# A change to a kernel

A Trainium2 kernel in raw Bass. Each change is traced through the code before it is run; then its result is given, and at the end why.

## The inputs

From the reference program:

~~~python
D_MODEL = 1024
BATCH = 1
SEQ = 512
DEPTH = 1
DEC_BATCH = 1
DEC_SEQ = 1024
PAST_LEN = 128
HEAD_DIM = 64
N_Q_A = 8
N_KV_A = 2
GROUP_A = N_Q_A // N_KV_A
N_HEADS_B = 8
WIDTH_A = N_Q_A * HEAD_DIM
WIDTH_B = N_HEADS_B * HEAD_DIM
MIX_WIDTH = WIDTH_A + WIDTH_B
KV_WIDTH_A = N_KV_A * HEAD_DIM
IN_PROJ_WIDTH = WIDTH_A + 2 * KV_WIDTH_A + 3 * WIDTH_B
Q_BLOCK = 128
GRID_W = 64
ROPE_AXIS_DIM = HEAD_DIM // 2
ROPE_THETA = 10000.0
NA_KH = 8
NA_KW = 16
D_FF = 2816
CONV_W = 3
PLE_DIM = 256
EPS = 1e-6
kernel_name = "hymba_gqa_natten_convffn_ple_encoder"
_drawn_inputs = setup_inputs
def setup_inputs(seed: int = 0) -> dict:
    key = jax.random.key(seed)
    ks = jax.random.split(key, 24)
    f32 = jnp.float32
    def nrm(k, shape, scale):
        return jax.random.normal(k, shape, f32) * scale
    def gain(k, shape):
        return 1.0 + 0.05 * jax.random.normal(k, shape, f32)
    return {
        "x_prompt": nrm(ks[0], (BATCH, SEQ, D_MODEL), 1.0),
        "x_sample": nrm(ks[1], (DEC_BATCH, DEC_SEQ, D_MODEL), 1.0),
        "p_prompt": nrm(ks[2], (DEPTH, BATCH, SEQ, PLE_DIM), 1.0),
        "p_sample": nrm(ks[3], (DEPTH, DEC_BATCH, DEC_SEQ, PLE_DIM), 1.0),
        "attn_norm": gain(ks[4], (DEPTH, D_MODEL)),
        "w_in": nrm(ks[5], (DEPTH, D_MODEL, IN_PROJ_WIDTH), D_MODEL ** -0.5),
        "q_norm_a": gain(ks[6], (DEPTH, HEAD_DIM)),
        "k_norm_a": gain(ks[7], (DEPTH, HEAD_DIM)),
        "rpb_b": nrm(ks[8], (DEPTH, N_HEADS_B, 2 * NA_KH - 1, 2 * NA_KW - 1), 0.1),
        "out_norm_a": gain(ks[9], (DEPTH, WIDTH_A)),
        "out_norm_b": gain(ks[10], (DEPTH, WIDTH_B)),
        "w_out": nrm(ks[11], (DEPTH, MIX_WIDTH, D_MODEL), MIX_WIDTH ** -0.5),
        "ffn_norm": gain(ks[12], (DEPTH, D_MODEL)),
        "w_up": nrm(ks[13], (DEPTH, D_MODEL, 2 * D_FF), D_MODEL ** -0.5),
        "conv_w": nrm(ks[14], (DEPTH, CONV_W, 2 * D_FF), CONV_W ** -0.5),
        "conv_b": nrm(ks[15], (DEPTH, 2 * D_FF), 0.02),
        "w_down": nrm(ks[16], (DEPTH, D_FF, D_MODEL), D_FF ** -0.5),
        "ple_norm": gain(ks[17], (DEPTH, D_MODEL)),
        "w_ple_gate": nrm(ks[18], (DEPTH, D_MODEL, D_MODEL), D_MODEL ** -0.5),
        "w_ple": nrm(ks[19], (DEPTH, PLE_DIM, D_MODEL), PLE_DIM ** -0.5),
        "final_norm": gain(ks[20], (D_MODEL,)),
    }
def setup_inputs(seed=0):
    import zlib
    import numpy as np
    out = dict(_drawn_inputs(seed))
    spreads = {}
    factors = {'conv_b': 4.965, 'ple_norm': 21.724}
    for name, (base, spread) in spreads.items():
        noise = np.random.default_rng([zlib.crc32(name.encode()), seed]).standard_normal(out[name].shape)
        drawn = base * np.exp(spread * noise) if base else spread * noise
        out[name] = __import__('jax').numpy.asarray(drawn.astype(out[name].dtype))
    for name, factor in factors.items():
        out[name] = (out[name] * factor).astype(out[name].dtype)
    return out
~~~

## The kernel

This version passes the check below. Parts that the changes do not touch are left out, as marked.

~~~python
from contextlib import ExitStack
import numpy as np
import concourse.bass as bass
from concourse import mybir
F32 = mybir.dt.float32
F32R = mybir.dt.float32r
ALU = mybir.AluOpType
ACT = mybir.ActivationFunctionType
AXX = mybir.AxisListType.X
P = 128
D = 1024
KT = D // P
TP, TS = 512, 1024
T = TP + TS
GT = 512
G = T // GT
DH = 64
# ... lines 18 to 52 left out
RPB_PADDED = (NA_ROWS + TAB_ROWS - 1, NA_COLS + TAB_COLS - 1)
# ... lines 54 to 64 left out
def build(nc, a):
    ctx = ExitStack()
    with ctx:
# ... lines 68 to 100 left out
        NH = c("NH", [KT, T], F32R)
        NL = c("NL", [KT, T], F32R)
# ... lines 103 to 108 left out
        H = c("H", [KT, T])
# ... lines 110 to 187 left out
        RA, RB, EX = over("RA", B0, [4, T], F32), over("RB", B0, [4, T], F32, KT * T * 4), over("EX", WH0, [4, T], F32)
# ... lines 189 to 210 left out
        def cols(g, n=GT):
            return slice(g * n, (g + 1) * n)
# ... lines 213 to 215 left out
        w_hi = sem("w_hi")
        w_lo = sem("w_lo")
        w_done = sem("w_done")
# ... lines 219 to 227 left out
        def load_weight(sp, n, slot, wait=True, row=None):
            if wait:
                at_least(sp, w_lo, n - 1)
            src = a["w"][bass.ds(n if row is None else row, 1)].rearrange("a p n -> p (a n)")
# ... lines 232 to 248 left out
        def split_lo(dve, n, slot):
            dve.wait_ge(w_hi, n + 1)
            nc.vector.tensor_tensor(WL[:, slot, :], raw[:, slot, :], WH[:, slot, :].bitcast(F32),
                                    ALU.subtract).then_inc(w_lo, 1)
# ... lines 253 to 262 left out
        def rms_sums(pe, parts, bank, tail=None):
# ... lines 264 to 278 left out
        def rms_spread(pe, call, b, number, bank, free=None):
            pe.wait_ge(st_r, call)
            if free is not None:
                pe.wait_ge(st_ok, free)
            for j in range(4):
                col = tok_r[:, 4 * b + j:4 * b + j + 1].to_broadcast([P, P])
                mm = nc.tensor.transpose(ps[:, bank, cols(j, P)], col, ident[:, :])
            mm.then_inc(st_bc, 1)
# ... lines 287 to 331 left out
        def s1_sync(sp):
# ... lines 333 to 345 left out
            def store_plain(i, slot):
# ... lines 347 to 350 left out
                else:
                    sp.wait_ge(HALF_LO[slot], 3 * splits_before(i + 1, slot))
                    high, low = (obh, obl) if slot else (oah, oal)
# ... lines 354 to 423 left out
        def s1_tensor(pe):
# ... lines 425 to 434 left out
            def spread(g):
# ... lines 436 to 596 left out
        def s1_vector(dve):
# ... lines 598 to 624 left out
            def rotary(i, g):
# ... lines 626 to 629 left out
                for half in range(2):
                    src, dst = cols(half, DH), cols(1 - half, DH)
# ... lines 632 to 641 left out
            def low_plain(i, slot, g):
# ... lines 643 to 645 left out
                low, whole, high = (x[slot][:, cols(g)] for x in ((oal, obl), (oa, ob), (oah, obh)))
# ... lines 647 to 786 left out
        def load_piece(kind, name, row, s, dst, done):
# ... lines 788 to 790 left out
            for half in range(2):
                src = a[name][bass.ds(row, 1), cols(2 * half + s, DH // 2), :].rearrange("a p n -> p (a n)")
                nc.sync.dma_start(dst[cols(half, DH // 2), :], src).then_inc(done, 16)
        def piece(name, row, s):
            return a[name][bass.ds(row, 1), cols(s, DH), :].rearrange("a p n -> p (a n)")
        def load_both(i, which, s, dst, done):
            src = a["heads"][bass.ds(i * 2 + which, 1), s:s + 1, 0:dst.shape[0], :].rearrange("a b p n -> p (a b n)")
            nc.sync.dma_start(dst, src).then_inc(done, 16)
# ... lines 799 to 843 left out
        def new_values(kind, p, m, after, values_b, mine=range(VBLOCKS)):
# ... lines 845 to 861 left out
        def s2_sync(sp):
            def load_table(i, s):
                if not isinstance(i, int) or i or s:
                    sp.wait_ge(tab[1 - s], i + s)
                    sp.sem_inc(sp_passed, 1)
                row = RPB_PADDED[1]
                for r in range(NA_ROWS):
                    src = bass.AP(tensor=a["rpb_tensor"], offset=(i * 2 + s) * (RPB_PADDED[0] * row) + row * r,
                                  ap=[[1, NA_COLS], [row, TAB_ROWS], [1, TAB_COLS]])
                    nc.sync.dma_start(TR[cols(r, NA_COLS), :, :], src).then_inc(t_ld[s], 16)
# ... lines 872 to 887 left out
            load_masks(0)
            load_table(0, 0)
            with sp.Fori(1, NPAIR_A) as i:
# ... lines 891 to 901 stand in the diff
                sp.sem_inc(sp_passed, 1)
                load_values("B", i)
                for s in range(2):
# ... lines 905 to 908 left out
                    if s == 0:
                        load_table(i, 1)
# ... lines 911 to 1145 left out
        def s2_scalar(act):
# ... lines 1147 to 1149 left out
            def values_b(p, block):
                act.wait_ge(v_rdy, value_fills(p, block) + 1)
                dst, src = value_part(block)
# ... lines 1153 to 1215 left out
            def square(p, g):
                act.wait_ge(o_done, p * 6 + (3 + g + 1 + O_FREE))
                act.wait_ge(o_acc, p * G + g + ACC_FREE_O)
                src = H[:, bass.ds(p, 1), cols(g)].rearrange("p a n -> p (a n)")
# ... lines 1220 to 1347 left out
        aq_ld, d_ld = [sem(f"aq_ld{x}") for x in range(2)], [sem(f"d_ld{x}") for x in range(2)]
        a_hi4, a_lo4, s_sum, s_hi, s_lo, t_sum, prod, u_copy, combo, d_hi, d_lo = (
# ... lines 1350 to 1357 left out
        acc_zero3, pl_rdy, gt_rdy, g_t, g_sig, g_mul, g_up, g_sq, g_acc, y_dve, y_pool, y_act, warmed = (
            sem(x) for x in ("acc_zero3", "pl_rdy", "gt_rdy", "g_t", "g_sig", "g_mul", "g_up", "g_sq", "g_acc", "y_dve", "y_pool", "y_act", "warmed"))
        CALL4, ROW4 = G + 2, G + 6
        CALL5, ROW5 = CALL4 + G, ROW4 + G
# ... lines 1362 to 1400 left out
        def load_quarter(sp, j, q):
            if q in (2, 3):
                sp.wait_ge(aq_ld[q % 2 ^ (q // 2)], quarter_landed(j, 3 - q))
            src = a["wu"][bass.ds((j - 1) * 4 + q, 1)].rearrange("a p n -> p (a n)")
# ... lines 1405 to 1431 left out
        def s3_tensor(pe):
            def spread(n):
# ... lines 1434 to 1503 left out
        def s3_scalar(act):
            act.wait_ge(pv_done, NPAIR * 6)
            for g in range(G):
                act.wait_ge(o_done, NPAIR * 6 - (G - 1 - g) + O_FREE)
                for k in first_order(g)[0 if g else 2:]:
                    nc.scalar.activation(NH[:, k, cols(g)], H[:, k, cols(g)], ACT.Copy).then_inc(oh_hi, 1)
# ... lines 1510 to 1516 left out
            def squares(i, second):
                for g in range(G):
# ... lines 1519 to 1521 left out
                    src = H[:, bass.ds(i * 2 + second, 1), cols(g)].rearrange("p a n -> p (a n)")
                    nc.scalar.activation(sqh[:, (3 * second + g) % 2, :], src, ACT.Square).then_inc(h_sq, 1)
# ... lines 1524 to 1537 left out
            nc.scalar.activation(gate0_h[:], raw[:, 1, :], ACT.Copy).then_inc(w_hi, 1)
# ... lines 1539 to 1542 left out
            def high(g, ks):
                last_out_ready(act, g)
                for k in ks:
                    act.wait_ge(n_n, KT * g + k + 1)
                    nc.scalar.activation(NH[:, k, cols(g)], H[:, k, cols(g)], ACT.Copy).then_inc(n_hi, 1)
# ... lines 1548 to 1568 left out
        def s3_vector(dve):
            dve.wait_ge(pv_done, NPAIR * 6)
            for g in range(G):
                for n, k in enumerate(first_order(g)):
# ... lines 1573 to 1575 left out
                    nc.vector.tensor_tensor(NL[:, k, cols(g)], H[:, k, cols(g)], NH[:, k, cols(g)].bitcast(F32),
                                            ALU.subtract).then_inc(oh_lo, 1)
# ... lines 1578 to 1611 left out
            def first_weights_low():
                split_lo(dve, FF0, 0)
                dve.wait_ge(w_hi, FF0 + 2)
                for half in range(2):
                    low = nc.vector.tensor_tensor(gate0_l[half][:], raw[:, 1, cols(half)], gate0_h[:, cols(half)].bitcast(F32), ALU.subtract)
                    if half:
                        low.then_inc(w_lo, 1)
# ... lines 1619 to 1628 left out
            def low(g, k):
                dve.wait_ge(n_hi, KT * g + k + 1)
                nc.vector.tensor_tensor(NL[:, k, cols(g)], H[:, k, cols(g)], NH[:, k, cols(g)].bitcast(F32),
                                        ALU.subtract).then_inc(n_lo, 1)
# ... lines 1633 to 1654 left out
        HALF = KT // 2
# ... lines 1656 to 1698 left out
        Z_CHUNKS = len(Z_PAIRS)
        Z_TASKS = ["P1", "P2", "P4", "P5", "P6", "P3", "P7"]
        NZ = len(Z_TASKS)
        Z_LAST = Z_CHUNKS * NZ - 1
        Z11, Z12, Z21, Z22 = range(4)
        LOW, TOP = slice(0, HALF), slice(HALF, KT)
        Z_WEIGHT = {"P1": RA[:, Z11], "P2": RA[:, Z12], "P4": RA[:, Z22], "P5": EX[:, 0], "P6": EX[:, 1], "P3": RA[:, Z12], "P7": RA[:, Z21]}
        Z_TOTAL = {"P1": H[:, TOP, cols(1)], "P2": H[:, LOW, cols(0)], "P3": H[:, LOW, cols(1)], "P4": H[:, TOP, cols(0)],
                   "P5": H[:, LOW, cols(2)], "P6": H[:, TOP, cols(2)], "P7": ACC7[:]}
        FACTORS, ALL_PRODUCTS, COMBOS, QUARTERS = 4 * (NJ - 2), products(LAST_J, X_P3), 4 * HALF, 32 * (NJ - 1)
# ... lines 1709 to 1717 left out
        def z_high(idx, side):
            if idx == 0:
                return NH[:, HALF + 2 * side:HALF + 2 * side + 2, cols(0)]
            return ZS[idx % 2][:, 2 * side, 0:z_columns(idx)]
        def z_low(idx, side):
            if idx == 0:
                return NL[:, 2 * side:2 * side + 2, cols(2)]
# ... lines 1725 to 1727 left out
        def z_banks(idx):
            first = 0 if idx % 2 else HALF
            return slice(first, first + HALF)
        def z_made(idx):
            return ALL_PRODUCTS + idx + 1
        def z_by_act(idx):
            return idx < NZ
        def z_evicted(eng, idx, second=True):
            if z_by_act(idx):
                eng.wait_ge(u_copy, copied(LAST_J, C_C11) + idx + 1)
            else:
                eng.wait_ge(combo, combined(LAST_J, B_C12) + idx - NZ + 1 + (idx == Z_LAST and second))
        def z_sum_count(n, name):
            return FACTORS + len(Z_SUMS) * n + Z_SUMS.index(name) + 1
        def z_lo_count(idx, side=1):
            return FACTORS + 2 * idx + side + 1
        def ring_landed(idx):
            slot = idx % len(RING)
            return ring_ld[slot], RING_BASE[slot] + 16 * (idx // len(RING) + 1)
        def last_task(name):
            return (Z_CHUNKS - 1) * NZ + Z_TASKS.index(name)
# ... lines 1749 to 1755 stand in the diff
                nc.sync.dma_start(a["act"][bass.ds(j, 1)].rearrange("a p n -> p (a n)"), ca[:]).then_inc(m_st, 16)
            def store_sums(q, odd):
                for name, t in ((("T3", TB), ("T2", TC), ("T4", TA)) if odd else (("T1", TA),)):
# ... lines 1759 to 1764 left out
            def load_down(j):
                if j == 0:
                    sp.wait_ge(s_lo, z_lo_count(last_task("P4")))
# ... lines 1768 to 1779 stand in the diff
                half, odd = divmod(at, 2)
                src = w_pairs[odd, z_pairs(n), :, cols(half)].rearrange("q p n -> p q n")
                done = {Z11: aq_ld[0], Z12: aq_ld[1], Z21: z_ld, Z22: z_ld}[at]
                nc.sync.dma_start(RA[:, at, 0:Z_PAIRS[n] * GT].rearrange("p (q n) -> p q n", n=GT), src).then_inc(done, 16)
            def load_input_z(idx):
                n, name = idx // NZ, Z_TASKS[idx % NZ]
                if name in ("P1", "P2", "P3"):
                    odd, g = {"P1": (0, 0), "P2": (1, 0), "P3": (1, 1)}[name]
                    src = act_pairs[odd, z_pairs(n), :, cols(g)]
                else:
                    src = a["act_t"][{"P5": 0, "P6": 1, "P7": 2, "P4": 3}[name], z_pairs(n)]
                dst = RING[idx % len(RING)][:, 0:z_columns(idx)].rearrange("p (q n) -> p q n", n=GT)
                nc.sync.dma_start(dst, src.rearrange("q p n -> p q n")).then_inc(ring_landed(idx)[0], 16)
            def load_residual(dst, rows, g, done):
                nc.sync.dma_start(dst, a["hT"][rows, :, cols(g)].rearrange("k p n -> p k n")).then_inc(piece_moved[done], 16)
            for x, q in enumerate(PLAIN_ORDER):
                sp.wait_ge(prod, x + 1)
# ... lines 1797 to 1801 left out
            def tile_loads(j, q, odd):
                sp.wait_ge(prod, products(j, X_A21))
# ... lines 1804 to 1806 left out
                sp.wait_ge(prod, products(j, X_P1))
                load_quarter(sp, j + 1, A11)
                sp.wait_ge(prod, products(j, X_P4))
                load_quarter(sp, j + 1, A22)
                sp.wait_ge(prod, products(j, X_P2))
# ... lines 1812 to 1820 left out
            sp.wait_ge(prod, products(LAST_J, X_P1))
# ... lines 1822 to 1832 left out
            sp.wait_ge(prod, products(LAST_J, X_P3))
            load_input_z(4)
            load_input_z(5)
            sp.wait_ge(s_lo, z_lo_count(0))
            load_input_z(6)
            for idx in range(Z_LAST - 1):
                n, x = divmod(idx, NZ)
                later = n + 1 < Z_CHUNKS
                sp.wait_ge(s_lo, z_lo_count(idx + 2))
# ... lines 1842 to 1848 left out
                for y in ([7, 8] if idx == 0 else [idx + 8]):
                    if y <= Z_LAST:
# ... lines 1851 to 1856 left out
                    load_weights_z(n + 1, Z11)
                if later and x == 3:
                    load_weights_z(n + 1, Z12)
# ... lines 1860 to 1869 stand in the diff
            for j in range(2, NJ):
                load_down(j)
                load_act(j)
# ... lines 1873 to 1881 left out
        def s4_pool(pool):
            pool.sem_inc(combo, 5)
            def weight_sum(j, x):
# ... lines 1885 to 1888 left out
                else:
                    pool.wait_ge(prod, products(j - 1, (X_P5, X_P6, X_P7, X_P3)[x]))
                if x % 2:
                    pool.wait_ge(s_sum, (j - 2) * 4 + (1 if x == 1 else 2))
                one, two, op = [(A_raw[:, A21, :], A_raw[:, A22, :], ALU.add), (S_raw[:, 0, :], A_raw[:, A11, :], ALU.subtract),
                                (A_raw[:, A11, :], A_raw[:, A21, :], ALU.subtract), (A_raw[:, A12, :], S_raw[:, 1, :], ALU.subtract)][x]
# ... lines 1895 to 1903 left out
            for g in range(G):
                for m in range(1, KT):
                    pool.wait_ge(f_sq, KT * g + m + 1)
                    if m == 1:
                        if g == 2:
                            pool.wait_ge(st_mm, CALL5)
# ... lines 1910 to 1914 left out
        def s4_tensor(pe):
# ... lines 1916 to 1934 left out
            for x, q in enumerate(PLAIN_ORDER):
# ... lines 1936 to 1944 left out
                mm.then_inc(prod, 1)
            def product(j, x):
# ... lines 1947 to 1949 left out
                if kind == "s":
                    pe.wait_ge(s_lo, (j - 2) * 4 + (part + 1))
# ... lines 1952 to 1958 left out
                if x == X_P4 and isinstance(j, int) and j == 2:
                    pe.wait_ge(n_lo, NTILE + 4 * HALF)
# ... lines 1961 to 1977 left out
                mm.then_inc(prod, 1)
# ... lines 1979 to 1983 left out
            def factor_product(idx):
                n = idx // NZ
                ah, al, bh, bl = z_high(idx, 0), z_low(idx, 0), z_high(idx, 1), z_low(idx, 1)
                pe.wait_ge(s_lo, z_lo_count(idx))
                for m in range(HALF):
# ... lines 1989 to 2002 left out
                    if m == HALF - 1 or idx == Z_LAST and m == 1:
                        mm.then_inc(prod, 1)
# ... lines 2005 to 2011 left out
            def tile_ready(j):
                pe.wait_ge(w_lo, down_tile(j) + 1)
                pe.wait_ge(d_lo, j + 1)
# ... lines 2015 to 2035 left out
        def s4_scalar(act):
            def sum_high(j, x):
                act.wait_ge(s_sum, (j - 2) * 4 + (x + 1))
                nc.scalar.activation(SH[:, x, :], S_raw[:, x, :], ACT.Copy).then_inc(s_hi, 1)
            def combo_high(n):
                for k in range(HALF):
                    if n > 2:
                        act.wait_ge(prod, PLAIN_ORDER.index(A11) + 1)
                    act.wait_ge(t_sum, T_ORDER.index(n) * HALF + k + 1)
                    nc.scalar.activation(high_combo(n, k), raw_combo(n, k), ACT.Copy).then_inc(n_hi, 1)
            def copy(j, x):
                act.wait_ge(prod, products(j, (X_A22, X_PLAIN, X_P1, X_P2)[x]))
# ... lines 2048 to 2051 left out
                src = ps[:, (7, 6, 0, 0)[x], :]
                dst = (u_g if x == C_GATE else u_a)[:, cols(0 if x < 2 else 1)]
                nc.scalar.activation(dst, src, ACT.Copy).then_inc(u_copy, 1)
            def centre(j, gate):
                if isinstance(j, int) and j < 2:
                    act.wait_ge(u_copy, 1 + gate if j == 0 else 2 + G * (2 - gate))
                else:
                    act.wait_ge(combo, combined(j, B_C21 if gate else B_C12))
                    act.wait_ge(u_copy, copied(j, C_GATE if gate else C_C11))
# ... lines 2061 to 2070 left out
            def plain_copy(x):
                for g in range(G):
                    act.wait_ge(prod, 2 * x + 2)
                    if g == 0:
                        act.wait_ge(tap, 4 + 4 * x)
                    nc.scalar.activation((u_a if x else u_g)[:, cols(g)], ps[:, PLAIN_BANKS["ga"[x]][g], :], ACT.Copy).then_inc(u_copy, 1)
            act.wait_ge(w_done, DOWN0)
            nc.scalar.activation(u_a[:], flat(ps[:, 0:3, :]), ACT.Copy).then_inc(u_copy, 1)
            nc.scalar.activation(u_g[:], flat(ps[:, 3:6, :]), ACT.Copy).then_inc(u_copy, 1)
# ... lines 2080 to 2113 left out
            def factor_high(idx):
                n, name = idx // NZ, Z_TASKS[idx % NZ]
                if idx == 0:
                    act.wait_ge(prod, products(LAST_J, X_P4))
                elif idx == 1:
                    act.wait_ge(prod, products(LAST_J, X_P2))
                else:
                    act.wait_ge(prod, z_made(idx - 2))
                if name in ("P5", "P6", "P3", "P7"):
                    act.wait_ge(s_sum, z_sum_count(n, {"P5": "S1", "P6": "S2", "P3": "S4", "P7": "S3"}[name]))
# ... lines 2124 to 2127 left out
                nc.scalar.activation(z_high(idx, 0), z_raw(idx, 0), ACT.Copy).then_inc(s_hi, 1)
                act.wait_ge(*ring_landed(idx))
                nc.scalar.activation(z_high(idx, 1), z_raw(idx, 1), ACT.Copy).then_inc(s_hi, 1)
            def factor_out(idx):
                name = Z_TASKS[idx]
                act.wait_ge(prod, z_made(idx))
                if name == "P7":
                    act.wait_ge(mul_ok, NJ)
                nc.scalar.activation(Z_TOTAL[name], ps[:, z_banks(idx), :], ACT.Copy, scale=-1.0 if name == "P4" else 1.0).then_inc(u_copy, 1)
            def down_high(j):
                n, s = down_tile(j), j % 2
                act.wait_ge(w_ld[s], landed(n, s))
                act.wait_ge(d_ld[s], act_landed(j, s))
                if j > 1:
                    act.wait_ge(w_done, n - 1)
# ... lines 2143 to 2150 stand in the diff
            copy(LAST_J, C_C11)
            factor_high(1)
            def embed_high(k):
# ... lines 2154 to 2158 left out
                nc.scalar.activation(PH[k][:], rstd_h[:], ACT.Copy).then_inc(p_hi, 1)
            for idx in range(Z_LAST + 1):
                if idx + 2 <= Z_LAST:
# ... lines 2162 to 2168 left out
                if idx == Z_LAST - 4:
                    embed_high(0)
            def rounded(g, half):
                for m in range(HALF * half, HALF * half + HALF):
                    if g < G - 1:
                        act.wait_ge(e_add, KT * g + m + 1)
                    elif m == 0:
                        act.wait_ge(w_done, down_tile(LAST_J) + 1)
                    nc.scalar.activation(NH[:, m, cols(g)], H[:, m, cols(g)], ACT.Copy).then_inc(f_hi, 1)
            def squared(g, ms):
                for m in ms:
                    act.wait_ge(e_add, KT * g + m + 1)
                    used = (KT - 1) * g + (max(m - 2, 1) if m > 1 else m - 1)
                    at_least(act, f_acc, used)
                    nc.scalar.activation(sqe[m % 2][:], H[:, m, cols(g)], ACT.Square).then_inc(f_sq, 1)
            for j in range(NJ):
                down_high(j)
                if j in (5, 6):
                    x = j - 5
                    act.wait_ge(p_ld, 16 * (x + 2))
# ... lines 2189 to 2204 stand in the diff
                    group_std(act, CALL5, 0, SUM_BANK5)
            group_std(act, CALL5, 1, SUM_BANK5)
            for half in range(2):
                rounded(G - 1, half)
        def s4_vector(dve):
            def sum_low(j, x):
# ... lines 2211 to 2213 left out
                nc.vector.tensor_tensor(SL[:, x, :], S_raw[:, x, :], SH[:, x, :].bitcast(F32), ALU.subtract).then_inc(s_lo, 1)
            def combo_low(n):
                for k in range(HALF):
                    dve.wait_ge(n_hi, NTILE + (n - 1) * HALF + k + 1)
                    if n in (1, 2):
                        dve.wait_ge(t_sum, (2 if n == 1 else 3) * HALF + k + 1)
                    nc.vector.tensor_tensor(low_combo(n, k), raw_combo(n, k), high_combo(n, k).bitcast(F32), ALU.subtract).then_inc(n_lo, 1)
            def taps(j, gate, xs):
                src, buf = (u_g, cg) if gate else (u_a, ca)
                f = j + NJ * gate
                t0 = j * 8 + 4 * (1 - gate)
                for x in xs:
                    w, to_, from_ = TAPS[x]
                    if x == 0:
                        dve.wait_ge(c_ok, j * 2 + 2 - gate)
                    if x > 1:
                        dve.wait_ge(tap, t0 + x - 1)
                    nc.vector.scalar_tensor_tensor(buf[:, to_], src[:, from_], convw[:, bass.ds(f, 1), w:w + 1].rearrange("p a b -> p (a b)"),
# ... lines 2232 to 2236 left out
            def input_sums(j, q, odd):
                dve.wait_ge(pr_ok, j + 1)
                if not odd:
# ... lines 2240 to 2243 left out
                    nc.vector.tensor_tensor(TA[:], ca[:, cols(1)], ca[:, cols(0)], ALU.subtract).then_inc(mul_ok, 1)
                    return
                dve.wait_ge(b12_ld, q * 16 + (B12_BASE + 16))
                nc.vector.tensor_tensor(TB[:], ca[:, cols(1)], TB[:], ALU.subtract).then_inc(t_ok, 1)
                dve.wait_ge(mul_ok, j)
                nc.vector.tensor_tensor(TC[:], ca[:, cols(1)], TA[:], ALU.subtract).then_inc(t_ok, 1)
                dve.wait_ge(t_ok, q * 2 + 2)
                dve.wait_ge(t_st, q * 64 + (T_BASE + 16))
                nc.vector.tensor_tensor(TA[:], TC[:], ca[:, cols(0)], ALU.subtract).then_inc(mul_ok, 1)
            def combine(j, x):
                dve.wait_ge(prod, products(j, (X_P6, X_P7, X_P5, X_P4, X_P3)[x]))
# ... lines 2255 to 2262 left out
            def combo_sum(n):
                for k in range(HALF):
                    one, two = {1: (H[:, k, cols(2)], H[:, k, cols(1)]), 3: (H[:, HALF + k, cols(2)], H[:, k, cols(2)]),
                                2: (H[:, HALF + k, cols(2)], raw_combo(1, k)), 4: (H[:, HALF + k, cols(1)], raw_combo(2, k))}[n]
                    if n in (2, 4):
                        dve.wait_ge(t_sum, (T_ORDER.index(n) - 1) * HALF + k + 1)
                    nc.vector.tensor_tensor(raw_combo(n, k), one, two, ALU.subtract).then_inc(t_sum, 1)
# ... lines 2270 to 2313 left out
            def factor_low(idx):
                for side in range(2):
                    dve.wait_ge(s_hi, FACTORS + 2 * idx + side + 1)
                    nc.vector.tensor_tensor(z_low(idx, side), z_raw(idx, side), z_high(idx, side).bitcast(F32), ALU.subtract).then_inc(s_lo, 1)
            def factor_sum(n, name):
                columns = slice(0, Z_PAIRS[n] * GT)
                w11, w12, w21, w22 = (RA[:, x, columns] for x in range(4))
                s1, s2 = (EX[:, x, columns] for x in range(2))
                if name == "S1":
                    dve.wait_ge(z_ld, 32 * (n + 1))
                    if n:
                        dve.wait_ge(s_lo, z_lo_count(NZ * (n - 1) + Z_TASKS.index("P5"), 0))
                        dve.wait_ge(s_sum, z_sum_count(n - 1, "S2"))
                    else:
                        dve.wait_ge(prod, products(LAST_J, X_P3))
                    out, one, two, op = s1, w21, w22, ALU.add
                elif name == "S2":
                    dve.wait_ge(aq_ld[0], QUARTERS + 16 * (n + 1))
                    dve.wait_ge(s_sum, z_sum_count(n, "S1"))
                    if n:
                        dve.wait_ge(s_lo, z_lo_count(NZ * (n - 1) + Z_TASKS.index("P6"), 0))
                    out, one, two, op = s2, s1, w11, ALU.subtract
                elif name == "S4":
                    dve.wait_ge(s_sum, z_sum_count(n, "S2"))
                    dve.wait_ge(s_lo, z_lo_count(NZ * n + Z_TASKS.index("P2"), 0))
                    out, one, two, op = w12, w12, s2, ALU.subtract
                else:
                    out, one, two, op = w21, w11, w21, ALU.subtract
                nc.vector.tensor_tensor(out, one, two, op).then_inc(s_sum, 1)
            def factor_out(idx):
                name = Z_TASKS[idx % NZ]
                for part in range(2 if idx == Z_LAST else 1):
                    rows = slice(2 * part, 2 * part + 2) if idx == Z_LAST else slice(0, HALF)
                    dve.wait_ge(prod, z_made(idx) + part)
# ... lines 2348 to 2350 left out
                    nc.vector.tensor_tensor(out, out, bank, ALU.subtract if name == "P4" else ALU.add).then_inc(combo, 1)
            def down_low(j):
                n, s = down_tile(j), j % 2
# ... lines 2354 to 2362 stand in the diff
            front(LAST_J)
            factor_low(0)
            taps(LAST_J, 1, (0, 1))
# ... lines 2366 to 2369 left out
            for idx in range(Z_LAST + 1):
                n, x = divmod(idx, NZ)
                if idx == Z_LAST:
# ... lines 2373 to 2375 left out
                if idx + 2 <= Z_LAST:
# ... lines 2377 to 2388 left out
                if idx == Z_LAST - 3:
                    embed_low(0)
            def rest(g, m):
                dve.wait_ge(f_hi, KT * g + m + 1)
                nc.vector.tensor_tensor(NL[:, m, cols(g)], H[:, m, cols(g)], NH[:, m, cols(g)].bitcast(F32),
                                        ALU.subtract).then_inc(f_lo, 1)
            def added(m):
                end_ready(dve, m)
                dve.wait_ge(piece_moved[4 + m // HALF], 16 * (G + 3))
# ... lines 2398 to 2400 left out
            P1, P5, P6, P7 = (Z_TOTAL[name] for name in ("P1", "P5", "P6", "P7"))
            ENDS = [(C11, C11, P1, 0, ("P1", "P2")), (C11, C11, RS[:, LOW, cols(0)], 1, 0), (P6, P6, P1, 0, ("P6",)), (P7, P7, P6, 2, ("P7",)),
                    (C21, C21, P7, 3, ("P4",)), (C21, C21, RS[:, TOP, cols(0)], 4, 1), (C12, C12, P6, 2, ("P3",)), (C12, C12, P5, 5, ("P5",)),
                    (C12, C12, RS[:, LOW, cols(1)], 6, 2), (C22, P7, P5, 3, ()), (C22, C22, RS[:, TOP, cols(1)], 7, 3)]
            def corner(k):
# ... lines 2406 to 2408 left out
                if isinstance(needs, int):
                    dve.wait_ge(piece_moved[needs], 16 * (G + 3))
                    nc.vector.tensor_tensor(out, one, two, ALU.add).then_inc(e_add, HALF)
# ... lines 2412 to 2415 left out
            for j in range(1, NJ):
# ... lines 2417 to 2419 left out
                if j in (6, 7):
                    x = j - 6
                    dve.wait_ge(p_hi, x + 2)
                    nc.vector.tensor_tensor(WL[:, x, :], PLE_raw[:, x, :], WH[:, x, :].bitcast(F32), ALU.subtract).then_inc(p_lo, 1)
# ... lines 2424 to 2435 left out
        NQ = KT // 2
        SCALED4 = FF0
        UNITS = [[(s, g) for s in range(2) for g in range(G)]] * (NQ - 1) + [[(s, g) for g in range(G) for s in range(2)]]
# ... lines 2439 to 2460 left out
        def s5_pool(pool):
            pool.wait_ge(st_mm, CALL5 + 2)
# ... lines 2463 to 2466 left out
            for g in range(1, G):
                pool.wait_ge(st_ok, ROW6 + g + 1)
                pool.wait_ge(y_act, KT * (g + 1) - sum(Y_DVE[:g + 1]))
                pool.wait_ge(g_up, 6 * NQ)
# ... lines 2471 to 2473 left out
        def s5_tensor(pe):
            def ple(q, c, ks):
                s, g = divmod(c, G)
                slot = (PLE0 + 3 * q) % 2
                for k in ks:
                    w = cols(2 * s + k, P)
                    mm = three_pass(ps[:, c, :], WH[:, slot, w], WL[:, slot, w], PH[k][:, cols(g)], PL[k][:, cols(g)], k == 0, k == 1)
                if k:
                    mm.then_inc(pl_rdy if c < 5 else w_done, 1)
            def gate(q, x, bank):
                s, g = UNITS[q][x]
                n = PLE0 + 3 * q + 1 + s
                if n == PLE0 + 1:
                    pe.wait_ge(p_lo, 3)
                else:
                    pe.wait_ge(w_lo, n + 1)
                for k in range(KT):
                    if q == 0 and s == 0:
                        pe.wait_ge(f_lo, KT * g + k + 1)
                    mm = project(ps[:, bank, :], n % 2, g, [k], k == 0, k == KT - 1)
                mm.then_inc(gt_rdy if g < G - 1 else w_done, 1)
            pe.wait_ge(p_lo, 2)
            for c in range(5):
                pe.wait_ge(e_add, KT * (G - 1) + c + 3)
                ple(0, c, (0,))
            pe.wait_ge(e_add, KT * (G - 1) + 1)
            pe.wait_ge(f_acc, (KT - 1) * 2)
            group_sums(pe, CALL5, acc_g[:, 1, :], 1, SUM_BANK5)
# ... lines 2502 to 2505 left out
            rms_spread(pe, CALL5, 0, ROW5 + 1, 5)
            gate(0, 0, 7)
            pe.wait_ge(f_acc, (KT - 1) * 3)
            group_sums(pe, CALL5, acc_g[:, 0, :], 2, SUM_BANK5)
            rms_spread(pe, CALL5 + 1, 1, ROW5 + 2, 5, ROW5 + 1)
            pe.wait_ge(st_std, CALL5 + 2)
            gate(0, 1, 6)
            rms_spread(pe, CALL5 + 2, 2, ROW5 + 3, 5, ROW5 + 2)
            for q in range(NQ):
                if q:
                    pe.wait_ge(w_lo, PLE0 + 3 * q + 1)
                    for c in range(6):
# ... lines 2518 to 2528 stand in the diff
                    if q == NQ - 1 and x in (3, 5):
                        g = (x - 3) // 2
                        rms_spread(pe, CALL6 + g, g, ROW6 + g + 1, ROW_BANKS[g])
            pe.wait_ge(g_acc, 6 * NQ)
            group_sums(pe, CALL6, acc_h[:, cols(2)], 2, SUM_BANK)
            rms_spread(pe, CALL6 + 2, 2, ROW6 + 3, ROW_BANKS[2])
        def s5_scalar(act):
            def row5(g):
                act.wait_ge(p_lo, 4)
                rms_row(act, ROW5 + g + 1, 5, rstd_h[:, cols(g)])
            def unit(q, x):
                u_ = 6 * q + x
# ... lines 2541 to 2554 stand in the diff
                    act.wait_ge(warmed, 1)
                    nc.scalar.activation(warm[:], eps[:], ACT.Sqrt).then_inc(warmed, 1)
            row5(0)
            group_std(act, CALL5, 2, SUM_BANK5)
            row5(1)
            for q in range(NQ):
# ... lines 2561 to 2565 left out
                for x in range(6):
# ... lines 2567 to 2569 left out
                    if x == 2 and q < NQ - 1:
                        split_hi(act, n + 3, (n + 1) % 2, None, W_SHIFT)
                    if q == NQ - 1 and x == 2:
                        group_std(act, CALL6, 0, SUM_BANK)
                    if q == NQ - 1 and x == 3:
                        rms_row(act, ROW6 + 1, ROW_BANKS[0], rstd_h[:, cols(0)])
                    if q == NQ - 1 and x in (3, 5):
# ... lines 2577 to 2583 left out
        def s5_vector(dve):
# ... lines 2585 to 2588 left out
            def unit(q, x, early=None, late=None):
                u_ = 6 * q + x
# ... lines 2591 to 2594 left out
                if u_:
                    dve.wait_ge(g_up, u_)
                else:
                    dve.wait_ge(f_acc, (KT - 1) * G)
                nc.vector.tensor_tensor(gate_t[:], bank, rstd_h[:, cols(g)], ALU.mult).then_inc(g_t, 1)
                if early:
# ... lines 2601 to 2607 stand in the diff
                        dve.wait_ge(w_done, PLE0 + 3 * q + 1 + W_SHIFT)
                    else:
                        dve.wait_ge(pl_rdy, 5)
                nc.vector.tensor_tensor(gate_t[:], gate_t[:], ps[:, c, :], ALU.mult).then_inc(g_mul, 1)
                dve.wait_ge(g_mul, u_ + 1)
                h = H[:, 2 * q + s, cols(g)]
                nc.vector.tensor_tensor(h, h, gate_t[:], ALU.add).then_inc(g_up, 1)
# ... lines 2615 to 2621 stand in the diff
            def rest(m):
# ... lines 2623 to 2628 stand in the diff
                    split_lo(dve, n + 1, (n + 1) % 2)
                if q == NQ - 1:
                    split_lo(dve, n + 2, n % 2)
                for x in range(6):
                    if q == 0 and x < G:
                        dve.wait_ge(st_ok, ROW5 + x + 1)
                    if q == NQ - 1 and x == 4:
                        dve.wait_ge(st_ok, ROW6 + 1)
                    if q == NQ - 1 and x == 4:
                        scaled(0, range(2))
                        unit(q, x, (0, [2]), (0, [3]))
                    elif q == NQ - 1 and x == 5:
                        scaled(0, range(4, 7))
# ... lines 2642 to 2651 stand in the diff
                    if q == NQ - 1 and x in (2, 4):
                        group_recip(dve, CALL6, x // 2 - 1)
            dve.wait_ge(st_ok, ROW6 + 2)
# ... lines 2655 to 2728 left out
def layout(x):
# ... lines 2730 to 2751 left out
    for j in range(1, NJ):
        content, gate = up(j, 0), up(j, 1)
# ... lines 2754 to 2769 left out
def program(nc, arrays):
# ... lines 2771 to 2779 left out
    a["heads"] = nc.dram_tensor("heads", ((N_IN - NA_TILES - 1) // 3 * 2, 2, P, T), F32, kind="Internal").ap()
    a["hT"] = nc.dram_tensor("hT", (KT, P, T), F32, kind="Internal").ap()
    a["act"] = nc.dram_tensor("act", (NJ, P, T), F32, kind="Internal").ap()
    a["act_t"] = nc.dram_tensor("act_t", (4, NJ // 2, P, GT), F32, kind="Internal").ap()
# ... lines 2784 to 2796 left out
~~~

## The check

Each version is built for the chip and then run in the instruction-level simulator with its race detector on. The run must end, and the outputs must be finite and agree with the reference within bounds. A version can fail by a data race, a semaphore race, a deadlock, NaN or inf, wrong values, a read of memory that it has not written, or a refusal by the build. The simulator fills memory that was never written with NaN and refuses most reads of bytes that still belong to an earlier tile. The race detector takes semaphore waits and drains, with what follows from them, as order. Queue order serves between TensorE's matmuls and transposes, except in the row-tile case below; on another engine it does not order a compute instruction's write after an earlier compute instruction's read, whatever the distance. It also counts as data races, when nothing orders them, two engines on one PSUM bank and 32-partition quadrant, reads included; two matmuls from different row tiles of one tiling mode into one bank and quadrant; and two Pool instructions in which different Q7 cores both read or both write the same 16 partitions, the cores being counted from each operand's start partition. A wait on an engine's compute instruction covers its earlier compute instructions. Most reads of SBUF or PSUM bytes last written under another tensor's name are refused, padding included.

## Change 1, to the kernel above

~~~diff
--- before.py
+++ after.py
@@ -891,11 +891,11 @@
                 for s in range(2):
                     scored_a(i - 1, s)
                     load_queries("A", i, s)
-            load_table(0, 1)
             scored_a(NPAIR_A - 1, 1)
             load_queries("B", 0, 1)
             load_keys("B", 0, 1)
             load_masks(1)
+            load_table(0, 1)
             with sp.Fori(1, NPAIR_B) as i:
                 load_table(i, 0)
                 sp.wait_ge(v_rdy, value_fills(i + (NPAIR_A - 1), VBLOCKS))
@@ -1749,7 +1749,9 @@
         DOWN_ORDER = [0, 1, 6, 7, 2, 3, 4, 5]
         def down_slots(j):
             s = j % 2
-            return HALF + s, (NH[:, HALF + 2 + s, cols(2)], NH[:, HALF + s, cols(2)]) if j < 2 else (NL[:, HALF + s, cols(2)], NH[:, HALF + 2 + s, cols(2)])
+            if j < 2:
+                return EX[:, 0, cols(s)], (NH[:, HALF + 2 + s, cols(2)], NH[:, HALF + s, cols(2)])
+            return NH[:, HALF + s, cols(2)].bitcast(F32), (NL[:, HALF + s, cols(2)], NH[:, HALF + 2 + s, cols(2)])
         def s4_sync(sp):
             def store_act(j):
                 sp.wait_ge(mul_ok, j + 1)
@@ -1768,12 +1770,12 @@
                 load_weight(sp, down_tile(j), j % 2, row=DOWN_ROW + j)
             def load_act(j):
                 if j < 2:
-                    sp.wait_ge(prod, z_made(Z_LAST - 1))
+                    sp.wait_ge(s_lo, z_lo_count(last_task("P5"), 0))
                 elif j < 4:
                     sp.wait_ge(w_done, down_tile(j - 2) + 1)
                 else:
                     sp.wait_ge(d_lo, j - 1)
-                nc.sync.dma_start(NH[:, HALF + j % 2, cols(2)].bitcast(F32), a["act"][j][:, cols(2)]).then_inc(d_ld[j % 2], 16)
+                nc.sync.dma_start(down_slots(j)[0], a["act"][j][:, cols(2)]).then_inc(d_ld[j % 2], 16)
             w_pairs = a["w"][DOWN_ROW:DOWN_ROW + NJ].rearrange("(q o) p n -> o q p n", o=2)
             act_pairs = a["act"].rearrange("(q o) p n -> o q p n", o=2)
             def load_weights_z(n, at):
@@ -1860,10 +1862,11 @@
                 if later and x == 4:
                     load_weights_z(n + 1, Z21)
             load_down(0)
+            load_act(0)
             load_down(1)
+            load_act(1)
             load_residual(RS[:, LOW, cols(0)], LOW, 0, 0)
-            load_act(0)
-            load_act(1)
+            sp.wait_ge(prod, z_made(Z_LAST - 1))
             load_residual(RS[:, TOP, cols(0)], TOP, 0, 1)
             load_residual(RS[:, LOW, cols(1)], LOW, 1, 2)
             load_residual(RS[:, TOP, cols(1)], TOP, 1, 3)
@@ -2143,8 +2146,10 @@
                 else:
                     act.wait_ge(s_lo, z_lo_count(Z_LAST))
                 nc.scalar.activation(NH[:, 2 * s:2 * s + 2, cols(2)], raw[:, s, :].rearrange("p (a n) -> p a n", a=2), ACT.Copy).then_inc(w_hi, 1)
-                k, (high, low) = down_slots(j)
-                nc.scalar.activation(high, NH[:, k, cols(2)].bitcast(F32), ACT.Copy).then_inc(d_hi, 1)
+                if j < 2:
+                    act.wait_ge(prod, z_made(Z_LAST - 1))
+                src, (high, low) = down_slots(j)
+                nc.scalar.activation(high, src, ACT.Copy).then_inc(d_hi, 1)
             front(LAST_J)
             factor_high(0)
             centre(LAST_J, 1)
@@ -2189,16 +2194,16 @@
                     if x:
                         act.wait_ge(w_sc, FF0 + 1)
                     nc.scalar.activation(WH[:, x, :], PLE_raw[:, x, :], ACT.Copy).then_inc(p_hi, 1)
-                if j in (9, 10, 11, 12):
-                    squared(0, range(2 * (j - 9), 2 * (j - 9) + 2))
-                if j in (12, 13):
-                    rounded(0, j - 12)
-                if j in (14, 15, 16, 17):
-                    squared(1, range(2 * (j - 14), 2 * (j - 14) + 2))
+                if j in (11, 12):
+                    rounded(0, j - 11)
+                if j in (13, 14, 15, 16):
+                    squared(0, range(2 * (j - 13), 2 * (j - 13) + 2))
+                if j in (14, 15):
+                    rounded(1, j - 14)
                 if j == 15:
                     embed_high(1)
-                if j in (17, 18):
-                    rounded(1, j - 17)
+                if j in (17, 18, 19, 20):
+                    squared(1, range(2 * (j - 17), 2 * (j - 17) + 2))
             for m in range(KT):
                 squared(G - 1, [m])
                 if m == 3:
@@ -2354,9 +2359,9 @@
                 dve.wait_ge(w_hi, n + 1)
                 nc.vector.tensor_tensor(NL[:, 2 * s:2 * s + 2, cols(2)], raw[:, s, :].rearrange("p (a n) -> p a n", a=2),
                                         NH[:, 2 * s:2 * s + 2, cols(2)].bitcast(F32), ALU.subtract).then_inc(w_lo, 1)
-                k, (high, low) = down_slots(j)
+                src, (high, low) = down_slots(j)
                 dve.wait_ge(d_hi, j + 1)
-                nc.vector.tensor_tensor(low, NH[:, k, cols(2)].bitcast(F32), high.bitcast(F32), ALU.subtract).then_inc(d_lo, 1)
+                nc.vector.tensor_tensor(low, src, high.bitcast(F32), ALU.subtract).then_inc(d_lo, 1)
             def embed_low(k):
                 dve.wait_ge(p_hi, 1 if k == 0 else 4)
                 nc.vector.tensor_tensor(PL[k][:], rstd_h[:], PH[k][:].bitcast(F32), ALU.subtract).then_inc(p_lo, 1)
@@ -2518,11 +2523,11 @@
                         pe.wait_ge(g_mul, 6 * (q - 1) + UNITS[q - 1].index(divmod(c, G)) + 1)
                         ple(q, c, (0, 1))
                 for x in range(2 if q == 0 else 0, 6):
+                    pe.wait_ge(g_acc, 6 * q + x - 1)
+                    gate(q, x, 7 - x % 2)
                     if q == 0 and x == 2:
                         pe.wait_ge(st_ok, ROW5 + 3)
                         ple(0, 5, (0, 1))
-                    pe.wait_ge(g_acc, 6 * q + x - 1)
-                    gate(q, x, 7 - x % 2)
                     if q == NQ - 1 and x in (2, 4):
                         pe.wait_ge(g_acc, 6 * q + x)
                         group_sums(pe, CALL6, acc_h[:, cols(x // 2 - 1)], x // 2 - 1, SUM_BANK)
@@ -2541,14 +2546,14 @@
                 s, g = UNITS[q][x]
                 act.wait_ge(g_t, u_ + 1)
                 nc.scalar.activation(gate_t[:], gate_t[:], ACT.Sigmoid).then_inc(g_sig, 1)
-                if u_ == 0:
-                    row5(2)
                 if u_ == 6 * NQ - 2:
                     group_std(act, CALL6, 1, SUM_BANK)
                 if u_ == 6 * NQ - 1:
                     rms_row(act, ROW6 + 2, ROW_BANKS[1], rstd_h[:, cols(1)])
                 act.wait_ge(g_up, u_ + 1)
                 nc.scalar.activation(ps[:, 7 - x % 2, :], H[:, 2 * q + s, cols(g)], ACT.Square).then_inc(g_sq, 1)
+                if u_ == 0:
+                    row5(2)
                 if u_ == 6 * NQ - 2:
                     nc.scalar.activation(warm[:], eps[:], ACT.Sigmoid).then_inc(warmed, 1)
                 if u_ == 6 * NQ - 1:
@@ -2601,7 +2606,6 @@
                     scaled(*early)
                 if u_ == 0:
                     group_recip(dve, CALL5, 2)
-                    rest(0)
                 dve.wait_ge(g_sig, u_ + 1)
                 if x == 0 or q == 0 and c == 5 or q == NQ - 1:
                     if c == 5 or q:
@@ -2615,7 +2619,6 @@
                 if late:
                     scaled(*late)
                 if u_ == 0:
-                    rest(1)
                     dve.wait_ge(acc_zero3, 1)
                 dve.wait_ge(g_sq, u_ + 1)
                 nc.vector.tensor_tensor(acc_h[:, cols(g)], acc_h[:, cols(g)], bank, ALU.add).then_inc(g_acc, 1)
@@ -2623,6 +2626,8 @@
                 dve.wait_ge(f_hi, KT * (G - 1) + m + 1)
                 nc.vector.tensor_tensor(NL[:, m, cols(G - 1)], H[:, m, cols(G - 1)], NH[:, m, cols(G - 1)].bitcast(F32),
                                         ALU.subtract).then_inc(f_lo, 1)
+            for m in range(KT):
+                rest(m)
             for q in range(NQ):
                 n = PLE0 + 3 * q
                 if q:
@@ -2642,10 +2647,9 @@
                         unit(q, x, (0, [7]))
                     else:
                         unit(q, x)
-                    if x == 0 and q == 0:
-                        for m in range(2, KT):
-                            rest(m)
-                    if x == 0 and q < NQ - 1:
+                    if x == 0 and 0 < q < NQ - 1:
+                        split_lo(dve, n + 2, n % 2)
+                    if x == 1 and q == 0:
                         split_lo(dve, n + 2, n % 2)
                     if x == 2 and q < NQ - 1:
                         split_lo(dve, n + 3, (n + 1) % 2)
~~~

### Trace

1. Hunks in order.
   - `s2_sync`: `load_table(0, 1)` moves behind `scored_a`, the B loads and `load_masks(1)` (TR, `tab[0]`, `sp_passed`).
   - `down_slots`, `load_act`, `s4_sync`, `down_high`, `down_low`: for j < 2 the act tile lands in `EX[:, 0, cols(s)]`, gated by `s_lo`. The old `prod` wait moves to SP and ACT.
   - ACT down loop: `rounded` runs earlier and `squared` later (NH, sqe, `f_hi`, `f_sq`).
   - `s5_tensor`: at q = 0, x = 2, `gate` goes ahead of `ple(0, 5)` (banks 7 and 5, WH/WL, `w_done`).
   - `s5_scalar`: `row5(2)` moves behind unit 0's Square.
   - `s5_vector`: all eight `rest(m)` run before the units, and `split_lo(n + 2)` for q = 0 moves from x == 0 to x == 1.

2. Table. `load_table(0, 1)` waits `tab[0] >= 1` and increments `sp_passed` once, as before. Could the later issue stall a load placed ahead of it? The bodies of `scored_a` and `load_masks` are left out. Nothing printed ahead of it needs table (0, 1), so no failure is shown here.

3. EX as landing place. `EX[:, 0]` is "S1", read by the S2 sum, by `z_high` for P5 side 0 and by `z_low` for P5 side 0. The DMA waits `s_lo >= z_lo_count(last_task("P5"), 0)`. That increment belongs to the DVE subtract, which itself waited for ACT's `s_hi`. A wait on an engine's compute instruction covers its earlier compute instructions, so the S1 and S2 sums are finished too. Each s takes 512 columns, 2048 bytes; the two cover columns 0..1023 of 1536. The name is EX at both write and read.

4. Could WH overwrite EX early? EX starts at WH0, so those 4096 bytes are WH slot 0. The printed write `WH[:, x, :]` comes at j = 5, behind `down_high(5)` with `w_done >= down_tile(5) - 1`. PE tiles up to 3 are then complete, and each passed `d_lo >= j + 1`. The reads for j = 0, 1 are therefore finished.

5. NH slots for j < 2. The high part goes to row HALF+2+s, the low part to HALF+s. ACT now waits `prod >= z_made(Z_LAST - 1)` before the high write, and DVE follows through `d_hi`. The order that the old DMA wait gave is kept. For j = 2 the DMA writes NH row HALF after `w_done >= down_tile(0) + 1`, so PE has read the low part. The residual loads keep their wait on SP.

6. ACT down loop. `rounded(0, ·)` at j = 11, 12 needs `e_add` 4 and 8. `rounded(1, ·)` at j = 14, 15 needs 12 and 16. Previously ACT first needed 16 at j = 16 (`squared(1, [4, 5])`). Does DVE deliver the last corner by j = 15? Its loop placement is left out, so this stays open. The `f_sq` order is still all of g = 0 (j = 13..16), then g = 1 (j = 17..20), inside NJ.

7. `rest(m)` first in stage 5. It needs `f_hi` 17..24, which come from `rounded(G - 1, ·)` before `s5_scalar`; no stage 5 unit is needed for them. `row5(2)` after the Square needs `g_up >= 1`, which DVE gives in unit 0 without waiting for `ROW5 + 3`. No cycle appears.

8. `s5_tensor`, q = 0. Which increment of `w_done` belongs to which tile? `ple` increments `w_done` only at c = 5, `gate` only at g = 2. Before the change: `ple(0, 5)` gave the first, `gate(0, 2)` the second and `gate(0, 5)` the third, that is tiles PLE0, PLE0+1, PLE0+2. DVE's line `dve.wait_ge(w_done, PLE0 + 3 * q + 1 + W_SHIFT)` shows the convention: tile n is finished at n + 1 + W_SHIFT.
   After it: x = 2 runs `gate(0, 2, 7)` first, so value PLE0 + 1 + W_SHIFT appears while `ple(0, 5)` has yet to read `WH[:, PLE0 % 2, ...]` and `WL[:, PLE0 % 2, ...]`.

9. Who trusts that value? Tile n + 2 goes into slot n % 2, as `split_lo(dve, n + 2, n % 2)` shows; for q = 0 this is the PLE tile's slot. `split_lo` waits only for `w_hi`, so protection against PE's reads rests on ACT's `split_hi(..., W_SHIFT)`. Its body is left out, but the same two-slot rule is printed in `down_high`: `act.wait_ge(w_done, n - 1)` for tile n. For tile PLE0 + 2 with the shift, that is PLE0 + 1 + W_SHIFT, exactly the value now given by the gate.

10. Could another wait order ACT's split behind `ple(0, 5)`? DVE takes `split_lo(n + 2)` after unit 1 and before unit 2, so ACT must have issued that `split_hi` before it can get `g_t` 3. Up to there ACT depends on DVE's units 0 and 1. Those need gates (0, 0) and (0, 1), `pl_rdy >= 5` (c = 0..4), the row semaphores, `f_acc`, `st_std`, `acc_zero3` and ACT's `g_sig` and `g_sq`. None of these covers `ple(0, 5)`. Its `st_ok >= ROW5 + 3` wait orders PE after ACT's row, not ACT's later split after PE.
   A schedule: `gate(0, 2)` completes, `w_done` rises, ACT writes WH slot PLE0 % 2 for tile PLE0 + 2, and PE reads that slot in `ple(0, 5)` with nothing between. DVE then writes WL in that slot in the same way.

11. Is it a hang instead? If ACT waited for the second increment, PE would still reach `ple(0, 5)`, because `row5(2)` is already issued in unit 0. DVE's unit 2 wants only PE's progress. Later q keep `ple` ahead of the gates, so their counts retain their meaning.

12. Weighing. The EX landing is closed by the `s_lo` wait, and the `e_add` timing at j = 15 is open but unsupported. The swapped `w_done` increments leave WH and WL of the PLE slot unprotected against the next split on every schedule. The detector works from semaphore order, so the forecast is a data race between ACT's (and DVE's) split of tile PLE0 + 2 and PE's `ple(0, 5)`. Wrong values would be only its possible consequence.

Verdict before the run: it fails with a data race (chance of passing: 6 in 100).

### Result

The version failed with a data race.

~~~text
RaceCondition: Single-core race (core 0)
WRITE(WH_67) without proper synchronization with prior op READ(WH_67) which is PE instruction #8398, but this WRITE is only synchronized with PE instructions through #8396.
Prior Instruction I-7678 :  PE Matmult out=[dt.float32@ps_set+2560:[[4096, 128], [1, 512]]] in=[dt.float32r@PL0_166_set+1024:[[1536, 128], [1, 512]], dt.float32r@WH_67_set+256:[[2048, 128], [1, 128]]] start_tensor_calc=False stop_tensor_calc=False tile_size=(128, 128) tile_position=(0, 0) 
Current Instruction I-10382 : ACT Activation wait:S[w_done]>=51 out=[dt.float32r@WH_67_set:[[2048, 128], [1, 1024]]] in=[dt.float32@raw_69_set:[[2048, 128], [1, 1024]], 0, 1, 0] func=ActivationFunctionType.Copy  update:S[w_hi]++1
~~~

## Trying a fix

Steps 8 to 10 found it. ps_set+2560, PL0 +1024 and WH_67 +256 are `ple(0, 5)`, #8398; the ACT write on `w_done>=51` is covered only through #8396. The product must precede that increment; restoring `ple` before `gate` also restores every later count.

~~~diff
--- before.py
+++ after.py
@@ -2524,9 +2524,9 @@
                         ple(q, c, (0, 1))
                 for x in range(2 if q == 0 else 0, 6):
-                    pe.wait_ge(g_acc, 6 * q + x - 1)
-                    gate(q, x, 7 - x % 2)
                     if q == 0 and x == 2:
                         pe.wait_ge(st_ok, ROW5 + 3)
                         ple(0, 5, (0, 1))
+                    pe.wait_ge(g_acc, 6 * q + x - 1)
+                    gate(q, x, 7 - x % 2)
                     if q == NQ - 1 and x in (2, 4):
                         pe.wait_ge(g_acc, 6 * q + x)
~~~

The first increment again follows the last read of slot PLE0 % 2, so ACT and, through `w_hi`, DVE write behind it. `ple(0, 5)` waits for `row5(2)`, now behind the first Square; that needs only gate (0, 0) and `pl_rdy` 5, both issued before, so no cycle is visible. The moved `split_lo` and later units may still hide a fault, but the reported race came late, which favours a pass. Chance of passing: 88 in 100.

The patched version passed the check.

The run confirms that the swapped order was the fault; the patched version was not run on a chip. The patch cures it and takes back one hunk: `gate(0, 2, 7)` again follows `ple(0, 5)` and its `st_ok` wait. "Restores every later count" is too wide: only the first changes meaning. "Needs only gate (0, 0) and `pl_rdy` 5" is false: `f_acc`, `p_lo` and row waits count too. Other hunks passed together, not singly.

## Why change 1 failed

Where a wait on a shared counter is all that guards the reuse of a slot, it must be met only after the old slot's last read. The rule comes from the code and the message. Before the change PE issued the PLE product ahead of the gate, so either increment covered its reads. A chip would be exposed too: the Trainium skill says engines run in parallel, ordered only by semaphores, and unsynchronized access to one memory is a real hazard. Not run there.

The trace in hindsight. The forecast was right, by the right cause; steps 8 and 9 decided it.

Step 6's "first needed 16 at j = 16" holds in effect: `squared(1, [4, 5])` asks for `e_add` 13 and 14, and with increments of HALF = 4, as the printed one is, 16 is the first value that meets them.

Step 3's "the S1 and S2 sums are finished too" rests on a left-out place: the call of the last chunk's S2 sum is not printed. Step 3 also misnames the readers: `z_high` and `z_low` are what the split writes, and its source operand is `z_raw`. Step 4 takes WH0 as the start of WH, also unprinted. Step 9 inferred the body of `split_hi`, and the message confirms the wait. Step 11's "DVE's unit 2 wants only PE's progress" is false: `unit` also waits for ACT's `g_sig` and `g_sq`, and the `split_lo` ahead of unit 2 waits for ACT's `w_hi`. No cycle follows, because `row5(2)` stands in unit 0. The patched version keeps the EX landing and the `e_add` order, and both passed under the check. It no longer has the WL exposure of step 10.

To carry over. When two producers on one engine share a counting semaphore and their order is swapped, list which increment now makes each awaited value, and check that every slot reuse behind it still follows the old slot's last read.
